# Reordering of the context output projection, modulation-weight steps and first PEER query work across the tensor, scalar and vector engines

A Trainium2 kernel in raw Bass, reviewed for correctness before it was run.

## The reference

~~~python
import math
import jax, jax.numpy as jnp
from jax import lax
import numpy as np
D_MODEL = 1024
BATCH = 1
SEQ = 256
DEPTH = 2
GRID_W = 64
CTX_LEN = 256
N_MIXERS = 2
Q_BLOCK = 128
NORM_EPS = 1e-6
ROPE_THETA = 10000.0
N_MOD = 6
MLA_HEADS = 8
MLA_Q_RANK = 384
MLA_KV_RANK = 256
MLA_NOPE_DIM = 128
MLA_ROPE_DIM = 64
MLA_V_DIM = 128
GQA_HEADS = 8
GQA_KV_HEADS = 2
GQA_GROUP = GQA_HEADS // GQA_KV_HEADS
GQA_HEAD_DIM = 128
PEER_HEADS = 8
PEER_N_KEYS = 128
PEER_N_EXPERTS = PEER_N_KEYS * PEER_N_KEYS
PEER_KEY_DIM = 256
PEER_HALF_DIM = PEER_KEY_DIM // 2
PEER_TOPK = 16
PEER_CHUNK = 128
kernel_name = 'hybrid_mla_gqa_peer_dit'
def rmsnorm(x, g):
    xf = x.astype(jnp.float32)
    y = xf * lax.rsqrt(jnp.mean(xf * xf, axis=-1, keepdims=True) + NORM_EPS)
    return (y * g.astype(jnp.float32)).astype(x.dtype)
def modulate(h, shift, scale):
    return h * (1 + scale) + shift
def axial_rope_tables(n_tokens, rot_dim, dtype):
    rows = n_tokens // GRID_W
    row = jnp.repeat(jnp.arange(rows, dtype=jnp.float32), GRID_W)
    col = jnp.tile(jnp.arange(GRID_W, dtype=jnp.float32), rows)
    d_axis = rot_dim // 2
    inv_freq = ROPE_THETA ** (-jnp.arange(0, d_axis, 2, dtype=jnp.float32) / d_axis)
    ang_r = row[:, None] * inv_freq
    ang_c = col[:, None] * inv_freq
    ang = jnp.concatenate([ang_r, ang_r, ang_c, ang_c], axis=-1)
    return jnp.cos(ang).astype(dtype), jnp.sin(ang).astype(dtype)
def apply_axial_rope(x, cos, sin):
    a1, a2, b1, b2 = jnp.split(x, 4, axis=-1)
    rot = jnp.concatenate([-a2, a1, -b2, b1], axis=-1)
    return x * cos + rot * sin
def sweep_query_blocks(fn, *qs):
    b, n = qs[0].shape[:2]
    nb = n // Q_BLOCK
    blocks = tuple(jnp.swapaxes(q.reshape((b, nb, Q_BLOCK) + q.shape[2:]), 0, 1) for q in qs)
    out = lax.map(lambda args: fn(*args), blocks)
    out = jnp.swapaxes(out, 0, 1)
    return out.reshape((b, n) + out.shape[3:])
def mla_project(h, w_in, q_norm, w_uq, kv_norm, w_ukv):
    b, n, _ = h.shape
    a = h @ w_in
    cq, ckv, k_rope = jnp.split(a, [MLA_Q_RANK, MLA_Q_RANK + MLA_KV_RANK], axis=-1)
    q = (rmsnorm(cq, q_norm) @ w_uq).reshape(b, n, MLA_HEADS, MLA_NOPE_DIM + MLA_ROPE_DIM)
    kv = (rmsnorm(ckv, kv_norm) @ w_ukv).reshape(b, n, MLA_HEADS, MLA_NOPE_DIM + MLA_V_DIM)
    q_nope, q_rope = jnp.split(q, [MLA_NOPE_DIM], axis=-1)
    k_nope, v = jnp.split(kv, [MLA_NOPE_DIM], axis=-1)
    return q_nope, q_rope, k_nope, k_rope, v
def mla_attend(q_n, q_r, k_n, k_r, v):
    scale = 1.0 / math.sqrt(MLA_NOPE_DIM + MLA_ROPE_DIM)
    s = (jnp.einsum('bqhd,bkhd->bhqk', q_n, k_n, preferred_element_type=jnp.float32)
         + jnp.einsum('bqhd,bkd->bhqk', q_r, k_r, preferred_element_type=jnp.float32))
    p = jax.nn.softmax(s * scale, axis=-1).astype(v.dtype)
    return jnp.einsum('bhqk,bkhd->bqhd', p, v)
def mla_mixer(h, hc, w_in, q_norm, w_uq, kv_norm, w_ukv, w_o, need_ctx):
    b, n, _ = h.shape
    cos, sin = axial_rope_tables(n, MLA_ROPE_DIM, h.dtype)
    qn, qr, kn, kr, v = mla_project(h, w_in, q_norm, w_uq, kv_norm, w_ukv)
    qr = apply_axial_rope(qr, cos[:, None, :], sin[:, None, :])
    kr = apply_axial_rope(kr, cos, sin)
    qn_c, qr_c, kn_c, kr_c, v_c = mla_project(hc, w_in, q_norm, w_uq, kv_norm, w_ukv)
    kn_all = jnp.concatenate([kn_c, kn], axis=1)
    kr_all = jnp.concatenate([kr_c, kr], axis=1)
    v_all = jnp.concatenate([v_c, v], axis=1)
    y = sweep_query_blocks(lambda a, r: mla_attend(a, r, kn_all, kr_all, v_all), qn, qr)
    y = y.reshape(b, n, MLA_HEADS * MLA_V_DIM) @ w_o
    y_c = None
    if need_ctx:
        y_c = mla_attend(qn_c, qr_c, kn_c, kr_c, v_c).reshape(b, hc.shape[1], MLA_HEADS * MLA_V_DIM) @ w_o
    return y, y_c
def gqa_project(h, w_qkv, q_norm, k_norm):
    b, n, _ = h.shape
    q, k, v = jnp.split(h @ w_qkv, [GQA_HEADS * GQA_HEAD_DIM, (GQA_HEADS + GQA_KV_HEADS) * GQA_HEAD_DIM], axis=-1)
    q = rmsnorm(q.reshape(b, n, GQA_KV_HEADS, GQA_GROUP, GQA_HEAD_DIM), q_norm)
    k = rmsnorm(k.reshape(b, n, GQA_KV_HEADS, GQA_HEAD_DIM), k_norm)
    v = v.reshape(b, n, GQA_KV_HEADS, GQA_HEAD_DIM)
    return q, k, v
def gqa_attend(q, k, v):
    scale = 1.0 / math.sqrt(GQA_HEAD_DIM)
    s = jnp.einsum('bqgrd,bkgd->bgrqk', q, k, preferred_element_type=jnp.float32)
    p = jax.nn.softmax(s * scale, axis=-1).astype(v.dtype)
    return jnp.einsum('bgrqk,bkgd->bqgrd', p, v)
def gqa_mixer(h, hc, w_qkv, q_norm, k_norm, w_o, need_ctx):
    b, n, _ = h.shape
    cos, sin = axial_rope_tables(n, GQA_HEAD_DIM, h.dtype)
    q, k, v = gqa_project(h, w_qkv, q_norm, k_norm)
    q = apply_axial_rope(q, cos[:, None, None, :], sin[:, None, None, :])
    k = apply_axial_rope(k, cos[:, None, :], sin[:, None, :])
    q_c, k_c, v_c = gqa_project(hc, w_qkv, q_norm, k_norm)
    k_all = jnp.concatenate([k_c, k], axis=1)
    v_all = jnp.concatenate([v_c, v], axis=1)
    y = sweep_query_blocks(lambda qb: gqa_attend(qb, k_all, v_all), q)
    y = y.reshape(b, n, GQA_HEADS * GQA_HEAD_DIM) @ w_o
    y_c = None
    if need_ctx:
        y_c = gqa_attend(q_c, k_c, v_c).reshape(b, hc.shape[1], GQA_HEADS * GQA_HEAD_DIM) @ w_o
    return y, y_c
def peer_ffn(h, w_query, sub_k1, sub_k2, u_tab, v_tab):
    b, n, d = h.shape
    nt = b * n
    t = h.reshape(nt, d)
    q = (t @ w_query).reshape(nt, PEER_HEADS, 2, PEER_HALF_DIM)
    s1 = jnp.einsum('thd,hkd->thk', q[:, :, 0], sub_k1, preferred_element_type=jnp.float32)
    s2 = jnp.einsum('thd,hkd->thk', q[:, :, 1], sub_k2, preferred_element_type=jnp.float32)
    v1, i1 = lax.top_k(s1, PEER_TOPK)
    v2, i2 = lax.top_k(s2, PEER_TOPK)
    cand = (v1[..., :, None] + v2[..., None, :]).reshape(nt, PEER_HEADS, PEER_TOPK * PEER_TOPK)
    cand_idx = (i1[..., :, None] * PEER_N_KEYS + i2[..., None, :]).reshape(nt, PEER_HEADS, PEER_TOPK * PEER_TOPK)
    top_s, top_pos = lax.top_k(cand, PEER_TOPK)
    expert_idx = jnp.take_along_axis(cand_idx, top_pos, axis=-1)
    gates = jax.nn.softmax(top_s, axis=-1).astype(h.dtype)
    def chunk(args):
        tc, ec, gc = args
        a = jax.nn.gelu(jnp.einsum('td,thkd->thk', tc, u_tab[ec]), approximate=False)
        return jnp.einsum('thk,thkd->td', gc * a, v_tab[ec])
    nc = nt // PEER_CHUNK
    out = lax.map(chunk, (t.reshape(nc, PEER_CHUNK, d),
                          expert_idx.reshape(nc, PEER_CHUNK, PEER_HEADS, PEER_TOPK),
                          gates.reshape(nc, PEER_CHUNK, PEER_HEADS, PEER_TOPK)))
    return out.reshape(b, n, d)
def setup_inputs(seed: int = 0) -> dict:
    key = jax.random.key(seed)
    ks = jax.random.split(key, 64)
    counter = [0]
    def nrm(shape, scale):
        k = ks[counter[0]]
        counter[0] += 1
        return jax.random.normal(k, shape, jnp.float32) * scale
    def gain(n):
        return 1.0 + nrm((n,), 0.02)
    d = D_MODEL
    inp = {
        'x': nrm((BATCH, SEQ, d), 1.0),
        'c': nrm((BATCH, d), 1.0),
        'ctx': nrm((BATCH, CTX_LEN, d), 1.0),
        'c_ctx': nrm((d,), 1.0),
    }
    for i in range(DEPTH):
        pre = 'l%d_' % i
        inp[pre + 'ada_w'] = nrm((d, N_MOD * d), 0.5 * d ** -0.5)
        inp[pre + 'ada_b'] = nrm((N_MOD * d,), 0.01)
        inp[pre + 'norm_mix'] = gain(d)
        inp[pre + 'norm_ffn'] = gain(d)
        if i % N_MIXERS == 0:
            inp[pre + 'mla_w_in'] = nrm((d, MLA_Q_RANK + MLA_KV_RANK + MLA_ROPE_DIM), d ** -0.5)
            inp[pre + 'mla_q_norm'] = gain(MLA_Q_RANK)
            inp[pre + 'mla_w_uq'] = nrm((MLA_Q_RANK, MLA_HEADS * (MLA_NOPE_DIM + MLA_ROPE_DIM)), MLA_Q_RANK ** -0.5)
            inp[pre + 'mla_kv_norm'] = gain(MLA_KV_RANK)
            inp[pre + 'mla_w_ukv'] = nrm((MLA_KV_RANK, MLA_HEADS * (MLA_NOPE_DIM + MLA_V_DIM)), MLA_KV_RANK ** -0.5)
            inp[pre + 'mla_w_o'] = nrm((MLA_HEADS * MLA_V_DIM, d), (MLA_HEADS * MLA_V_DIM) ** -0.5)
        else:
            inp[pre + 'gqa_w_qkv'] = nrm((d, (GQA_HEADS + 2 * GQA_KV_HEADS) * GQA_HEAD_DIM), d ** -0.5)
            inp[pre + 'gqa_q_norm'] = gain(GQA_HEAD_DIM)
            inp[pre + 'gqa_k_norm'] = gain(GQA_HEAD_DIM)
            inp[pre + 'gqa_w_o'] = nrm((GQA_HEADS * GQA_HEAD_DIM, d), (GQA_HEADS * GQA_HEAD_DIM) ** -0.5)
        inp[pre + 'peer_w_query'] = nrm((d, PEER_HEADS * PEER_KEY_DIM), d ** -0.5)
        inp[pre + 'peer_k1'] = nrm((PEER_HEADS, PEER_N_KEYS, PEER_HALF_DIM), PEER_HALF_DIM ** -0.5)
        inp[pre + 'peer_k2'] = nrm((PEER_HEADS, PEER_N_KEYS, PEER_HALF_DIM), PEER_HALF_DIM ** -0.5)
        inp[pre + 'peer_u'] = nrm((PEER_N_EXPERTS, d), d ** -0.5)
        inp[pre + 'peer_v'] = nrm((PEER_N_EXPERTS, d), 1.0)
    inp['norm_out'] = gain(d)
    return inp
def reference(x, c, ctx, c_ctx,
              l0_ada_w, l0_ada_b, l0_norm_mix, l0_norm_ffn,
              l0_mla_w_in, l0_mla_q_norm, l0_mla_w_uq, l0_mla_kv_norm, l0_mla_w_ukv, l0_mla_w_o,
              l0_peer_w_query, l0_peer_k1, l0_peer_k2, l0_peer_u, l0_peer_v,
              l1_ada_w, l1_ada_b, l1_norm_mix, l1_norm_ffn,
              l1_gqa_w_qkv, l1_gqa_q_norm, l1_gqa_k_norm, l1_gqa_w_o,
              l1_peer_w_query, l1_peer_k1, l1_peer_k2, l1_peer_u, l1_peer_v,
              norm_out):
    layers = [
        dict(ada_w=l0_ada_w, ada_b=l0_ada_b, norm_mix=l0_norm_mix, norm_ffn=l0_norm_ffn,
             mixer=(l0_mla_w_in, l0_mla_q_norm, l0_mla_w_uq, l0_mla_kv_norm, l0_mla_w_ukv, l0_mla_w_o),
             peer=(l0_peer_w_query, l0_peer_k1, l0_peer_k2, l0_peer_u, l0_peer_v)),
        dict(ada_w=l1_ada_w, ada_b=l1_ada_b, norm_mix=l1_norm_mix, norm_ffn=l1_norm_ffn,
             mixer=(l1_gqa_w_qkv, l1_gqa_q_norm, l1_gqa_k_norm, l1_gqa_w_o),
             peer=(l1_peer_w_query, l1_peer_k1, l1_peer_k2, l1_peer_u, l1_peer_v)),
    ]
    mixers = (mla_mixer, gqa_mixer)
    xc = ctx
    for i in range(DEPTH):
        p = layers[i]
        need_ctx = i < DEPTH - 1
        mod = jax.nn.silu(c) @ p['ada_w'] + p['ada_b']
        mod_c = jax.nn.silu(c_ctx) @ p['ada_w'] + p['ada_b']
        sh_a, sc_a, g_a, sh_f, sc_f, g_f = [m[:, None, :] for m in jnp.split(mod, N_MOD, axis=-1)]
        csh_a, csc_a, cg_a, csh_f, csc_f, cg_f = jnp.split(mod_c, N_MOD, axis=-1)
        h = modulate(rmsnorm(x, p['norm_mix']), sh_a, sc_a)
        hc = modulate(rmsnorm(xc, p['norm_mix']), csh_a, csc_a)
        y, y_c = mixers[i % N_MIXERS](h, hc, *p['mixer'], need_ctx=need_ctx)
        x = x + g_a * y
        h = modulate(rmsnorm(x, p['norm_ffn']), sh_f, sc_f)
        x = x + g_f * peer_ffn(h, *p['peer'])
        if need_ctx:
            xc = xc + cg_a * y_c
            hc = modulate(rmsnorm(xc, p['norm_ffn']), csh_f, csc_f)
            xc = xc + cg_f * peer_ffn(hc, *p['peer'])
    return rmsnorm(x, norm_out)
_drawn_inputs = setup_inputs
def setup_inputs(seed=0):
    import zlib
    import numpy as np
    out = dict(_drawn_inputs(seed))
    spreads = {}
    factors = {'l0_norm_mix': 4.983,
     'l0_mla_q_norm': 7.521,
     'l0_mla_kv_norm': 4.278,
     'l1_ada_b': 2.704,
     'l1_norm_mix': 8.0,
     'l1_gqa_q_norm': 8.0,
     'l1_gqa_k_norm': 8.0,
     'norm_out': 7.697,
     'l1_norm_ffn': 6.757}
    for name, (base, spread) in spreads.items():
        noise = np.random.default_rng([zlib.crc32(name.encode()), seed]).standard_normal(out[name].shape)
        drawn = base * np.exp(spread * noise) if base else spread * noise
        out[name] = __import__('jax').numpy.asarray(drawn.astype(out[name].dtype))
    for name, factor in factors.items():
        out[name] = (out[name] * factor).astype(out[name].dtype)
    return out
~~~

## The kernel before

This version passed the check below.

Parts that the change does not touch are left out, as marked.

~~~python
import math
from contextlib import ExitStack
import numpy as np
import concourse.bass as bass
from concourse import mybir
F32, BF16, U32, I32 = mybir.dt.float32, mybir.dt.bfloat16, mybir.dt.uint32, mybir.dt.int32
ALU = mybir.AluOpType
ACT = mybir.ActivationFunctionType
AX = mybir.AxisListType
P = 128
D = 1024
KD = D // P
CTX, SEQ = 256, 256
TOK = CTX + SEQ
NC = TOK // P
CC = CTX // P
EPS = 1e-6
H = 8
NOPE, ROPE = 128, 64
QR, KVR = 384, 256
KQ, KKV = QR // P, KVR // P
HALF = 384
GKV = 2
NKEY = 128
TOPK = 16
MODW = 6 * D
LAYERS = 2
SH_A, SC_A, G_A, SH_F, SC_F, G_F = range(6)
LAT, CON = 0, 1
NEG = -3.0e38
GRP = 4
NG = TOPK // GRP
RING = TOPK
IN_ROWS = 15
Q = 32
NQ = P // Q
ADA = NQ * 512
ADA_ROUNDS = MODW // ADA
ROUNDS = ((0, 0), (0, 1), (0, 2), (1, 0), (1, 2), (1, 1))
FIRST = H * NC
ORDER = (0, 1, 2, 3, 2, 3)
UNITS = H * len(ORDER)
SLOTS = UNITS * TOPK
GATE_AT, FFN_AT = (8 * TOPK - 4, 20 * TOPK, 40 * TOPK - 4), 11 * TOPK + 4
GQK = 1.0 / math.sqrt(P)
LAT_Q = (6, 7, 4) + (6,) * 5
LAT_K = (7, 6, 4) + (7,) * 5
LAT_T = ((6, 7), (6, 7)) + ((4, 5),) * 6
LAT_O = (6, 6) + (4,) * 6
LAST = (FIRST - 1, UNITS - 1)
LAST_BANKS = (6, 7)
# ... lines 52 to 67 left out
class Kernel:
# ... lines 69 to 71 left out
    def sem(self, name):
        self.names += 1
        handle = self.nc.alloc_semaphore(name=f"{name}_{self.names}")
# ... lines 75 to 86 left out
    def build(self):
        nc = self.nc
        with ExitStack() as ctx:
            self.ctx = ctx
            sb = lambda n, s, d=F32: ctx.enter_context(nc.sbuf_tensor(n, s, d))
# ... lines 92 to 100 left out
            self.bank = [ctx.enter_context(nc.psum_tensor(f"bank{i}", [P, 512], F32)) for i in range(8)]
# ... lines 102 to 123 left out
    def ada_weights(self, layer, i, k):
        return self.dram["ada"][layer, i * KD + k]
    def places(self):
        v = self.view
        A, X, S = self.arena, self.aux, self.small
# ... lines 129 to 223 left out
    def trunk(self):
# ... lines 225 to 231 left out
        rows = [self.aux[:, 6784:7296], self.aux[:, 0:512]]
        rows_late = self.qk[:, 512:1024]
        gains = self.aux[:, 2816:3328]
        rope_rows_ctx = v(self.aux, 3328, CC, 2 * ROPE)
        an_ctx, kr_ctx, junk_ctx = v(self.aux, 512, 2, 2 * HALF), v(self.aux, 2048, 2, ROPE), self.aux[:, 2176:2816]
        an_lat, junk_lat, kr_lat = self.qk[:, 0:768], self.qk[:, 768:1408], v(self.qk, 1408, 2, ROPE)
        qk_ctx = [[self.qk[:, 768 * i + 256 * j:768 * i + 256 * j + 256] for j in range(3)] for i in range(2)]
        probs_ctx, pT_ctx = v(self.aux, 3840, CC, CTX), v(self.aux, 4352, CC, CTX)
        next1 = [self.hT[0][:, :, P * i:P * i + P] for i in range(2)]
        wq_next, keys_next = [v(self.hT_lat_flat, KD * P * i, KD, P) for i in range(2)], v(self.aux, 4352, 2, NKEY)
        qn_lat, qr_lat = [self.qk[:, 512 * i:512 * i + 256] for i in range(2)], [self.qk[:, 512 * i + 256:512 * i + 512] for i in range(2)]
        kn_lat = self.qk[:, 1024:1536]
        h_lat = h[:, CC * D:]
        def slot_at(at):
            return h_lat if at == IN_ROWS else in_arena[:, at, :]
        probs_lat, pT_lat = v(h_lat, 0, 2, TOK), v(h_lat, 1024, NC, 256)
        ssq, var, std, rstd = self.stat
        assq, avar, astd, arstd = self.an_stat
        nmax, nbias, rsum, rinv = self.soft
        Q_BANK, S_BANK = bank[4], bank[5]
        scale = 1.0 / math.sqrt(NOPE + ROPE)
        steps = LAYERS * ADA_ROUNDS * KD
        self.modd = nc.dram_tensor("mod_rows", (2, LAYERS * MODW), F32, kind="Internal").ap()
        M1, M0 = self.M1, self.M0
        def ada_place(n):
            if n < 40:
                return n % 8 if n < 32 else 4 + n % 4
            return (4, 5, 6, 4, 5, 4, 5, 4)[n - 40]
        def ada_slot(n):
            return ada_slots[8 if n > 7 and ada_place(n) == 7 else ada_place(n)]
        def ada_last_use(n):
            return max((m for m in range(n) if ada_place(m) == ada_place(n)), default=None)
        ADA_AFTER = (range(14, 16), range(16, 20), range(20, 24), range(24, 27), range(27, 30), range(30, 32), range(32, 34), range(34, 36),
                     range(36, 38), range(38, 40))
        OUT_AFTER = {6: (0, 1), 7: (2, 3), 8: (4, 5), 9: (6,)}
        def rows_of(r):
            return rows_late if r == len(ROUNDS) - 1 else rows[r % 2]
        def ada_turn(n):
            return sum(1 for m in range(n + 1) if ada_place(m) == ada_place(n))
        ident_loaded, x_ctx_loaded, c_loaded, silu_done, cs_zero, ada_used, gains_loaded, bank_taken, rows_done, stored = (
            sem(n) for n in ("ident_loaded", "x_ctx_loaded", "c_loaded", "silu_done", "cs_zero", "ada_used", "gains_loaded", "bank_taken", "rows_done", "stored"))
        ada_loaded = [sem(f"ada_loaded{i}") for i in range(8)]
        rows_loaded = [sem(f"bias_loaded{i}") for i in range(2)]
        ctx_rows_loaded = sem("ctx_rows_loaded")
        rstd0_done, m_done, m0_copied, x_lat_loaded, nt_moved = (sem(n) for n in ("rstd0_done", "m_done", "m0_copied", "x_lat_loaded", "nt_moved"))
        w_in_loaded = [sem(f"w_in_loaded{i}") for i in range(2)]
        small_loaded, w_uv_loaded, rope_lat_loaded = (sem(n) for n in ("small_loaded", "w_uv_loaded", "rope_lat_loaded"))
        w_o_loaded = [sem(f"w_o_loaded{i}") for i in range(2)]
        head_loaded = [sem(f"head_loaded{i}") for i in range(6)]
        part_loaded = [sem(f"part_loaded{i}") for i in range(4)]
        sq_done, mean_done, sqrt_done, h_ready, nt_done, nt_copied = (
            sem(n) for n in ("sq_done", "mean_done", "sqrt_done", "h_ready", "nt_done", "nt_copied"))
        a_done, asq_done, amean_done, asqrt_done, rstd_done, an_scaled, an_read, at_done, at_copied, v_done, v_copied = (
            sem(n) for n in ("a_done", "asq_done", "amean_done", "asqrt_done", "rstd_done", "an_scaled", "an_read", "at_done", "at_copied", "v_done", "v_copied"))
        qp_done, kp_done, qn_copied, qr_copied, kn_copied, s_done, mx_done, exp_done, p_ready, pt_done, pt_copied, pv_done, o_copied = (
            sem(n) for n in ("qp_done", "kp_done", "qn_copied", "qr_copied", "kn_copied", "s_done", "mx_done", "softmax_exp_done", "p_ready", "pt_done", "pt_copied", "pv_done", "o_copied"))
        y_done, added, fsq_done, fmean_done, fsqrt_done, hf_ready, ft_done, ft_copied = (
            sem(n) for n in ("y_done", "added", "fsq_done", "fmean_done", "fsqrt_done", "hf_ready", "ft_done", "ft_copied"))
        wq_loaded, next_loaded, evac_done = [sem(f"wq_loaded{i}") for i in range(2)], sem("next_loaded"), sem("evac_done")
        keys_loaded, q_done, q_copied, sc_done, tops_done, later_copied, later_done = (
            sem(n) for n in ("keys_loaded", "q_done", "q_copied", "sc_done", "tops_done", "later_copied", "later_done"))
        iota_done, token, idx_ready, top_ready, gate_done = (sem(n) for n in ("iota_done", "token", "idx_ready", "top_ready", "gate_done"))
        gathered = [sem(f"gathered{i}") for i in range(16)]
        slots_free, dots_done, gelu_done, gate_ready, gid_done, diag_ready, acc_free = (
            sem(n) for n in ("slots_free", "dots_done", "gelu_done", "gate_ready", "gid_done", "diag_ready", "acc_free"))
        chain, warmed, part_used, acc_copied, closed, half_summed, half_added, rows_turned = (
            sem(n) for n in ("chain", "warmed", "part_used", "acc_copied", "closed", "half_summed", "half_added", "rows_turned"))
        kv_loaded, gqa_loaded, rows1_loaded = (
            sem(n) for n in ("kv_loaded", "gqa_loaded", "rows1_loaded"))
# ... lines 301 to 317 left out
        THIRD = 2 * H + 2
# ... lines 319 to 360 left out
        G_Y = (4, 5)
        LATE_S = (4, 7)
        RAW = (0, 1, 2, "q0", 3, "q1", "l0", "l1")
        RAW_COUNT = (1, 2, 3, 4, 5, 6, 8, 9)
        RAW_BANK = (6, 6, 6, 4, 6, 5, 7, 1)
        TURN_BANK = (7, 7, 7, 0, 7, 1, 6, 0)
        MIX_TO = (0, P, 0, 3 * P)
# ... lines 368 to 376 left out
        with nc.Block() as block:
            @block.sync
            def _(sp):
                def ada(n):
                    last = ada_last_use(n)
                    if last is not None:
# ... lines 383 to 396 left out
                for n in range(2):
                    ada(n)
                sp.dma_start(x[:, 0:CC], d["tokens"][:, 0:CC]).then_inc(x_ctx_loaded, 16)
                sp.dma_start(ident[:], d["ident"]).then_inc(ident_loaded, 16)
                for n in range(2, 8):
                    ada(n)
                for i in range(2):
                    sp.dma_start(self.w_in[i], d["w_in"][i].rearrange("p (k n) -> p k n", k=KD)).then_inc(w_in_loaded[i], 16)
# ... lines 405 to 407 left out
                for n in range(8, 10):
                    ada(n)
                sp.dma_start(self.w_uv, d["w_uv"]).then_inc(w_uv_loaded, 16)
                head(0, False)
                head(1, False)
                sp.dma_start(x[:, CC:], d["tokens"][:, CC:]).then_inc(x_lat_loaded, 16)
                for n in range(10, 14):
                    ada(n)
                head(2, False)
                head(3, False)
                for n in range(14, 32):
                    if n == 15:
                        sp.wait_ge(nt_done, 2 * CC)
                    ada(n)
                    if n >= 20 and n % 3 == 2 and (n - 20) // 3 + 4 < H:
                        sp.wait_ge(kp_done, (n - 20) // 3 + 1)
                        head((n - 20) // 3 + 4, False)
                for i in range(4):
                    sp.wait_ge(ada_used, 25 + i)
                    sp.dma_start(self.w_o_first[:, 2 * i:2 * i + 2, :], d["w_o0"][:, 2 * i:2 * i + 2, :]).then_inc(w_o_loaded[i // 2], 16)
                    ada(32 + i)
                sp.wait_ge(at_done, 2 * CC)
                sp.wait_ge(asq_done, 2 * CC)
                job(0)
                for n in range(36, 40):
                    ada(n)
                sp.wait_ge(kp_done, 7)
                head(0, True)
                sp.wait_ge(kp_done, 8)
                head(1, True)
                for n in range(40, 43):
                    ada(n)
                sp.wait_ge(qr_copied, H)
                sp.dma_start(self.rope_cols, d["rope_cols"][:, CTX:]).then_inc(rope_lat_loaded, 16)
                sp.wait_ge(pv_done, H)
                sp.dma_start(keys_next, self.keys_of_job(0, 1)).then_inc(next_loaded, 16)
                for n in range(43, 45):
                    ada(n)
                sp.wait_ge(ada_used, 43)
                for side in range(2):
                    sp.dma_start(wq_next[side], self.w_query_tiles(0, 2 + side)).then_inc(next_loaded, 16)
                for n in range(45, steps):
                    ada(n)
                sp.wait_ge(stored, 16 * NQ * LAYERS * ADA_ROUNDS)
                sp.dma_start(self.rope_rows, d["rope_rows"][:, CC:]).then_inc(rope_lat_loaded, 16)
                for j in range(2, 7):
# ... lines 454 to 528 left out
            def _(pool):
# ... lines 530 to 559 left out
                for n in range(SLOTS):
# ... lines 561 to 597 left out
                    elif pos < 6:
                        pool.wait_ge(ada_used, max(m for m in range(steps) if ada_place(m) == pos) + 1)
                    elif pos == 6:
                        pool.wait_ge(kp_done, H)
# ... lines 602 to 610 left out
            def _(pe):
                def ada(n):
                    pe.wait_ge(ada_loaded[ada_place(n)], 16 * ada_turn(n))
                    if n % KD == 0 and n:
# ... lines 615 to 704 left out
                for n in range(6):
                    ada(n)
                pe.wait_ge(ident_loaded, 16)
                pe.wait_ge(h_ready, 1)
                transposes(0, h, (bank[5], bank[6]), nt_done)
                ada(6)
                pe.wait_ge(h_ready, 2)
                transposes(1, h, (bank[7], bank[4]), nt_done)
                ada(7)
                pe.wait_ge(rows_done, 1)
                for j in range(4):
# ... lines 716 to 727 left out
                for n in range(8, 10):
                    ada(n)
                pe.wait_ge(an_read, 1)
                an_transposes(an_ctx[:, 0], (bank[5], bank[6]))
                for n in range(10, 12):
                    ada(n)
                pe.wait_ge(w_uv_loaded, 16)
                pe.wait_ge(at_copied, 6)
# ... lines 736 to 739 left out
                for n in range(12, 14):
                    ada(n)
                pe.wait_ge(at_copied, 12)
                value_rows(1, 0, bank[3])
# ... lines 744 to 768 left out
                            at = t * 256 + c * P
                            last = nc.tensor.transpose(bank[5][:, at:at + P], probs_ctx[:, c, t * P:(t + 1) * P], ident[:])
                    last.then_inc(pt_done, 1)
                def ctx_values(u):
                    pe.wait_ge(pt_copied, u + 1)
                    if u:
                        pe.wait_ge(o_copied, u)
                    for t in range(CC):
                        last = nc.tensor.matmul(bank[6][:, u % 2 * 256:u % 2 * 256 + 256], V[:, t, u * P:(u + 1) * P], pT_ctx[:, t, :], start=(t == 0), stop=(t == CC - 1))
                    last.then_inc(pv_done, 1)
                def out_head(c, hd, banks):
                    pe.wait_ge(o_copied, hd + 1)
                    pe.wait_ge(w_o_loaded[hd // 4], 32)
                    for n in range(2):
                        last = nc.tensor.matmul(banks[n][:], hT_at(hd, c * P, P), self.w_o_first[:, hd, n * 512:(n + 1) * 512], start=(hd == 0), stop=(hd == H - 1))
                        if c == 0 and hd == H - 1:
                            last.then_inc(y_done, 1)
                    if c and hd % 2:
                        last.then_inc(y_done, 1)
                ctx_proj(0)
                for u in range(H + 2):
                    if u < H:
                        ctx_scores(u)
                    if u + 1 < H:
                        ctx_proj(u + 1)
                    if 1 <= u <= H:
                        ctx_transposes(u - 1)
                    if u >= 2:
                        ctx_values(u - 2)
                    if u in OUT_AFTER:
                        for hd in OUT_AFTER[u]:
                            out_head(0, hd, (bank[4], bank[7]))
                    for n in ADA_AFTER[u]:
                        ada(n)
                out_head(0, H - 1, (bank[4], bank[7]))
                pe.wait_ge(silu_done, 2)
                for n in range(40, 43):
                    ada(n)
                pe.wait_ge(hf_ready, 1)
                transposes(0, h, (bank[6], bank[7]), ft_done)
                pe.wait_ge(ft_copied, 2)
                first_query(0, 0)
                pe.wait_ge(keys_loaded, 16)
                pe.wait_ge(q_copied, 1)
                score(0, self.keys).then_inc(sc_done, 1)
                for n in range(43, 45):
                    ada(n)
                for hd in range(4):
                    out_head(1, hd, (bank[6], bank[7]))
                first_query(1, 0)
                for n in range(45, 47):
                    ada(n)
                for hd in range(4, H):
                    out_head(1, hd, (bank[6], bank[7]))
                pe.wait_ge(q_copied, 2)
                pe.wait_ge(tops_done, 1)
                score(1, keys_next).then_inc(sc_done, 1)
                ada(47)
                def lat():
                    yield 1
                    pe.wait_ge(h_ready, 3)
                    transposes(2, h, (bank[6], bank[7]), nt_done)
                    yield 3
                    pe.wait_ge(h_ready, 4)
                    pe.wait_ge(nt_copied, 16)
                    transposes(3, h, (bank[6], bank[7]), nt_done)
                    yield 4
                    pe.wait_ge(nt_copied, 24)
                    in_half(2, 0, bank[6])
                    yield 5
                    in_half(2, 1, bank[7])
                    yield 9
                    pe.wait_ge(an_scaled, 6)
                    an_transposes(an_lat, (bank[6], bank[7]))
                    yield 10
                    pe.wait_ge(at_copied, 18)
                    in_half(3, 0, bank[6])
                    yield 11
                    in_half(3, 1, bank[7])
                    yield 15
                    pe.wait_ge(an_scaled, 8)
                    an_transposes(an_lat, (bank[6], bank[7]))
                    yield 17
                    pe.wait_ge(at_copied, 24)
                    value_rows(2, 0, bank[6])
                    value_rows(2, 1, bank[7])
                    yield 19
                    pe.wait_ge(v_copied, 6)
                    value_rows(3, 0, bank[6])
                    value_rows(3, 1, bank[7])
                    def q_of(hd):
                        if hd == 1:
# ... lines 861 to 1156 left out
                def combine(n, g):
# ... lines 1158 to 1161 left out
                    for half in range(2):
                        k = g * GRP + 2 * half
                        s = n * TOPK + k
                        if n % H == 0 and k == 0:
# ... lines 1166 to 1168 left out
                            elif n == 0:
                                pe.wait_ge(bank_taken, LAYERS * ADA_ROUNDS)
                        first = n % H == 0 and k == 0
                        if half and closes(n, g):
# ... lines 1173 to 1236 left out
            def _(act):
# ... lines 1238 to 1324 left out
                def ffn_norm(c, i=None):
# ... lines 1326 to 1329 left out
                    nc.scalar.activation(std[:, c:c + 1], var[:, c:c + 1], ACT.Sqrt).then_inc(fsqrt_done, 1)
                def first_queries(e, c, layer=0):
                    act.wait_ge(q_done, 32 * layer + 2 * c + e + 1 + 2 * (c and layer))
                    if c and layer:
# ... lines 1334 to 1381 left out
                    for k in range(GRP):
                        last = nc.scalar.mul(self.gid[:, k, :], self.ident2, self.gate[:, m % 4, g * GRP + k:g * GRP + k + 1])
                    last.then_inc(gid_done, 1)
                def copy_closed(n):
                    act.wait_ge(slots_free, (n * TOPK + TOPK // 2) // 2)
                    for r in range(2):
                        for m in range(2):
                            nc.scalar.copy(evac_stage(n // H)[r][:, 512 * m:512 * m + 512], bank[2 * r + m][:]).then_inc(acc_copied, 1)
                def group(n, g):
                    for part, (lo, hi) in enumerate(group_parts(n, g)):
                        count = parts_ahead(n, g) + part + 1
                        if n in LAST and g == NG // 2 and part == 1:
                            copy_closed(n)
                        ks = slice(g * GRP + lo, g * GRP + hi)
                        act.wait_ge(dots_done, count)
                        nc.scalar.activation(self.w[:, n % 2, ks], self.a[:, n % 2, ks], ACT.Gelu).then_inc(gelu_done, 1)
                        act.wait_ge(gelu_done, count)
                        act.wait_ge(gid_done, n * NG + g + 1)
                        for k in range(g * GRP + lo, g * GRP + hi):
                            s = n * TOPK + k
                            if s >= 8:
                                act.wait_ge(slots_free, (s - 8) // 2 + 1)
                            nc.scalar.mul(self.dg[:, s % 8, :], self.gid[:, k % GRP, :], self.w[:, n % 2, k:k + 1]).then_inc(diag_ready, 1)
                    if g + 1 < NG:
                        if n or g:
                            gated_identities(n, g + 1)
                    elif n + 1 < UNITS and not start_of(n) and not start_of(n + 1):
                        gated_identities(n + 1, 0)
                warm_sqrt()
                ffn_norm(0)
                row_copies(0, (bank[6], bank[7]), ft_done, ft_copied, 0)
                act.wait_ge(rows_done, LAYERS * ADA_ROUNDS - 1)
                first_queries(0, 0)
                first_rows(1, 1)
                first_queries(1, 0)
                gates(0)
                first_rows(1, 2)
                act.wait_ge(stored, 16 * NQ * (LAYERS * ADA_ROUNDS - 1))
                gated_identities(0, 0)
                group(0, 0)
                ffn_norm(1)
                warm_gelu()
                row_copies(1, (bank[6], bank[7]), ft_done, ft_copied, 2)
                first_queries(0, 1)
                def lat():
                    lower = bank[6], bank[7]
                    yield 2
                    first_copies(2, lower, range(KD))
                    yield 4
                    first_copies(3, lower, range(KD))
                    for c, at in ((2, 7), (3, 13)):
                        yield at
                        if c == 3:
                            act.wait_ge(at_done, 6)
                        else:
                            act.wait_ge(stored, 16 * NQ * LAYERS * ADA_ROUNDS)
                        an_squares(c, lower, junk_lat)
                        yield at + 1
                        an_sqrt(c)
                        warm_gelu()
                        yield at + 2
                        if c == 3:
                            act.wait_ge(at_done, 6)
                        an_scale(c, an_lat, lower)
                        yield at + 3
                        for j in range(6):
                            act.wait_ge(at_done, 2 * c + j // 3 + 1)
                            src, dst = bank[6 + j // 3][:, (j % 3) * P:(j % 3 + 1) * P], cT[:, j, c * P:(c + 1) * P]
                            if j < 5:
                                nc.scalar.mul(dst, src, self.gcol[:, j:j + 1]).then_inc(at_copied, 1)
                            else:
                                nc.scalar.copy(dst, src).then_inc(at_copied, 1)
# ... lines 1454 to 1640 left out
                def second_layer():
# ... lines 1642 to 1660 left out
                    row_copies(2, (bank[2], bank[3]), ft_done, ft_copied, 8)
                    first_queries(0, 0, 1)
                    turned_copies(6)
                    raw_squares(7)
                    first_queries(1, 0, 1)
                    raw_sqrt(7)
                    gates(FIRST, False)
# ... lines 1668 to 1689 left out
                for n in range(UNITS):
# ... lines 1691 to 1694 left out
                    for g in range(NG):
# ... lines 1696 to 1700 left out
                        if start_of(n):
                            if g == 0:
                                first_queries(1, 1)
                                copy_first_later(0)
                                gated_identities(n, 1)
# ... lines 1706 to 1713 left out
                        elif n == FIRST + 1:
                            if g == 0:
                                third_queries()
                            if g == 1:
                                copy_later(1)
                                first_queries(0, 1, 1)
                                first_queries(1, 1, 1)
                                copy_first_later(1)
                                copy_queries(THIRD + 1)
# ... lines 1723 to 1734 left out
            def _(dve):
                count = [0]
                def link(ins):
                    count[0] += 1
                    ins.then_inc(chain, 1)
                    dve.wait_ge(chain, count[0])
                def ada_rows(r):
                    at = rows_of(r)
                    dve.wait_ge(rows_loaded[r % 2], 16 * NQ * (r // 2 + 1))
# ... lines 1744 to 1795 left out
                link(nc.vector.tensor_tensor(self.ident2, ident[:, 0:64], ident[:, 64:P], ALU.add))
                ada_rows(0)
                dve.wait_ge(m_done, 1)
                columns = bank[1][:].rearrange("p (j s n) -> p j s n", j=4, s=4)[:, :, :, 0:4]
# ... lines 1800 to 1817 left out
                            nc.vector.tensor_scalar(dst, src, self.gcol[:, j:j + 1], None, ALU.mult).then_inc(at_copied, 1)
                        else:
                            nc.vector.tensor_copy(dst, src).then_inc(at_copied, 1)
                def rotate(dst, b, hd):
                    dve.wait_ge(qn_copied, hd + 1)
                    nc.vector.tensor_tensor(dst, b[:, 256:512], self.rope_cols, ALU.mult).then_inc(qr_copied, 1)
                def ctx_maxima(u):
                    dve.wait_ge(s_done, u + 1)
                    at = slice(2 * u, 2 * u + 2)
                    link(nc.vector.tensor_reduce(nmax[:, at], bank[3][:].rearrange("p (c n) -> p c n", c=CC), AX.X, ALU.max, negate=True))
                    nc.vector.tensor_scalar(nbias[:, at], nmax[:, at], scale, None, ALU.mult).then_inc(mx_done, 1)
                def normalise(hd, probs, width):
                    dve.wait_ge(exp_done, 2 * hd + 2)
                    i = 2 * (hd % H)
                    link(nc.vector.reciprocal(rinv[:, i:i + 2], rsum[:, i:i + 2]))
                    nc.vector.tensor_tensor(probs, probs, rinv[:, i:i + 2].unsqueeze(2).broadcast_to([P, 2, width]), ALU.mult).then_inc(p_ready, 1)
                def ctx_out(u):
                    dve.wait_ge(pv_done, u + 1)
                    nc.vector.tensor_copy(hT_at(u, 0, CTX), bank[6][:, u % 2 * 256:u % 2 * 256 + 256]).then_inc(o_copied, 1)
                rotate(qk_ctx[0][1], bank[1], 0)
                for u in range(H + 2):
                    if 1 <= u <= H:
                        normalise(u - 1, probs_ctx, CTX)
                    if u < H:
                        ctx_maxima(u)
                    for r in range(1, LAYERS * ADA_ROUNDS - 2):
                        if u == (0, 1, 3, 6)[r]:
                            ada_rows(r)
                    if u + 1 < H:
                        if u:
                            dve.wait_ge(s_done, u)
                        rotate(qk_ctx[(u + 1) % 2][1], bank[1], u + 1)
                    if u >= 2:
                        ctx_out(u - 2)
                ada_rows(LAYERS * ADA_ROUNDS - 2)
                def add_half(c, n, b, gate_row, done, value):
                    dve.wait_ge(done, value)
                    xs = x[:, c, 512 * n:512 * n + 512]
                    link(nc.vector.tensor_tensor(b[:], b[:], gate_row[:, 512 * n:512 * n + 512], ALU.mult))
                    link(nc.vector.tensor_tensor(xs, xs, b[:], ALU.add))
                def add_mix(c, banks, gate_row, done, waits):
                    for n in range(2):
                        add_half(c, n, banks[n], gate_row, done, waits[n])
                    dve.sem_inc(added, 1)
                def ffn_rstd(c, i=None):
                    i = c if i is None else i
                    dve.wait_ge(fsq_done, i + 1)
                    nc.vector.tensor_scalar(var[:, c:c + 1], ssq[:, c:c + 1], 1.0 / D, EPS, ALU.mult, ALU.add).then_inc(fmean_done, 1)
                    dve.wait_ge(fsqrt_done, i + 1)
                    link(nc.vector.reciprocal(rstd[:, c:c + 1], std[:, c:c + 1]))
                def top16(out_v, out_i, src, work):
                    link(nc.vector.max(out_v[:, 0:8], src))
                    link(nc.vector.max_index(out_i[:, 0:8], out_v[:, 0:8], src))
                    link(nc.vector.match_replace(work, out_v[:, 0:8], src, NEG))
                    link(nc.vector.max(out_v[:, 8:16], work))
                    link(nc.vector.max_index(out_i[:, 8:16], out_v[:, 8:16], work))
                def tops(m, side, src):
                    e = entry(m)
                    top16(e[:, 16 * side:16 * side + 16], e[:, 32 + 16 * side:48 + 16 * side].bitcast(U32), src, self.tmp)
                def tops_now(m, side, ci):
                    tops(m + 8 * ci, side, S_BANK[:, (2 * side + ci) * NKEY:(2 * side + ci + 1) * NKEY])
                def choose(m, stage):
                    e = entry(m)
                    if stage == 1:
                        val = v(e, 0, 2, TOPK)
                        link(nc.vector.tensor_copy(self.indf, v(e, 32, 2, TOPK, dtype=U32)))
                        link(nc.vector.tensor_tensor(self.C, val[:, 0, :].unsqueeze(2).broadcast_to([P, TOPK, TOPK]),
                                                     val[:, 1, :].unsqueeze(1).broadcast_to([P, TOPK, TOPK]), ALU.add))
                        both = self.C.rearrange("p a b -> p (a b)")
# ... lines 1887 to 1910 left out
                        js = slice(8 * half, 8 * half + 8)
                        if half:
                            link(nc.vector.match_replace(both, self.top[:, 0:8], both, NEG))
                        link(nc.vector.max(self.top[:, js], both))
                        link(nc.vector.max_index(self.pos[:, js], self.top[:, js], both))
                        link(nc.vector.tensor_scalar(self.posi[:, 0, js], self.pos[:, js], 4, None, ALU.logical_shift_right))
                        link(nc.vector.tensor_scalar(self.posi[:, 1, js], self.pos[:, js], TOPK - 1, None, ALU.bitwise_and))
                        link(nc.vector.tensor_tensor(self.OH8, self.posi[:, :, js].unsqueeze(3).broadcast_to(shape),
                                                     self.iota.unsqueeze(1).unsqueeze(1).broadcast_to(shape), ALU.is_equal))
                        link(nc.vector.tensor_tensor(self.OH8, self.OH8, self.indf.unsqueeze(2).broadcast_to(shape), ALU.mult))
                        link(nc.vector.tensor_reduce(self.sel[:, :, js], self.OH8, AX.X, ALU.add))
                        link(nc.vector.scalar_tensor_tensor(out=self.idx[:, m % 4, js], in0=self.sel[:, 0, js], scalar=float(NKEY), in1=self.sel[:, 1, js],
                                                            op0=ALU.mult, op1=ALU.add))
                        dve.sem_inc(idx_ready, 1)
                    link(nc.vector.tensor_scalar(self.nb, self.top[:, 0:1], -1.0, None, ALU.mult))
                    dve.sem_inc(top_ready, 1)
                def finish_gates(m):
                    dve.wait_ge(gate_done, m + 1)
                    link(nc.vector.reciprocal(self.er, self.es))
                    link(nc.vector.tensor_scalar(self.gate[:, m % 4, :], self.gate[:, m % 4, :], self.er, None, ALU.mult))
                    dve.sem_inc(gate_ready, 1)
                def dots(n, g, ks):
                    for o in ks:
                        k = g * GRP + o
                        s = n * TOPK + k
                        at, c = self.place[s], chunk_of(n)
                        dve.wait_ge(gathered[at], 16 * self.turn[s])
                        last = nc.vector.tensor_tensor_reduce(
                            out=slot_at(at)[:, 0:D], in0=slot_at(at)[:, 0:D], in1=h[:, c * D:(c + 1) * D], scale=1.0, scalar=0.0,
                            op0=ALU.mult, op1=ALU.add, accum_out=self.a[:, n % 2, k:k + 1])
                        if o + 1 in [hi for _, hi in group_parts(n, g)]:
                            last.then_inc(dots_done, 1)
                dve.wait_ge(ctx_rows_loaded, 48)
                add_mix(0, (bank[4], bank[7]), self.mix_rows[:, 0], y_done, (1, 2))
                ffn_rstd(0)
                norm_rows(0, self.mix_rows[:, 1], self.gate_f, hf_ready)
                first_mean(1)
                dve.wait_ge(sc_done, 1)
                for side in range(2):
                    tops_now(0, side, 0)
                dve.sem_inc(tops_done, 1)
                dve.wait_ge(stored, 16 * NQ * (LAYERS * ADA_ROUNDS - 1))
                choose_first(0)
                first_rstd(1)
                finish_gates(0)
                dots(0, 0, range(GRP))
                ada_rows(LAYERS * ADA_ROUNDS - 1)
                add_mix(1, (bank[6], bank[7]), self.mix_rows[:, 0], y_done, (6, 6))
                ffn_rstd(1)
                norm_rows(1, self.mix_rows[:, 1], self.gate_f, hf_ready)
                def add_output(e, stage, other):
                    c = ORDER[e]
                    for m in range(2):
                        dve.wait_ge(slots_free, (e + 1) * H * TOPK // 2) if m else dve.wait_ge(closed, 2 * e + 2)
                        dve.wait_ge(acc_copied, 4 * e + 2 * m + 2)
                        part, even = stage[:, 512 * m:512 * m + 512], other[:, 512 * m:512 * m + 512]
                        link(nc.vector.tensor_tensor(part[0:64], bank[m][64:P, :], even[0:64], ALU.add))
                        link(nc.vector.tensor_tensor(part[64:P], bank[2 + m][0:64, :], even[64:P], ALU.add))
                    dve.sem_inc(acc_free, 1)
                    if e % 2 == 0:
                        dve.wait_ge(rows_spread, (1, 5, 7)[e // 2])
                    link(nc.vector.tensor_tensor(stage, stage, self.gate_f, ALU.mult))
                    link(nc.vector.tensor_tensor(x[:, c, :], x[:, c, :], stage, ALU.add))
                    dve.sem_inc(evac_done, 1)
                def add_last_half(e):
                    c = ORDER[e]
                    for m in range(2):
                        b, cols = bank[LAST_BANKS[m]], slice(512 * m, 512 * m + 512)
                        dve.wait_ge(slots_free, (e + 1) * H * TOPK // 2) if m else dve.wait_ge(half_summed, e // NC + 1)
# ... lines 1980 to 2253 left out
def rope_tables(rot):
    rows = SEQ // 64
    row, col = np.repeat(np.arange(rows), 64), np.tile(np.arange(64), rows)
# ... lines 2257 to 2264 left out
def kernel(**inputs):
# ... lines 2266 to 2282 left out
    arrays = {
        "c_cols": np.stack([g["c"][0], g["c_ctx"]]).reshape(2, KD, P).transpose(2, 1, 0),
        "tokens": np.concatenate([g["ctx"][0], g["x"][0]]).reshape(NC, P, D).transpose(1, 0, 2),
        "ident": np.eye(P, dtype=np.float32),
        "ada": np.stack([g[f"l{i}_ada_w"].reshape(KD, P, ADA_ROUNDS, ADA).transpose(2, 0, 1, 3).reshape(-1, P, ADA) for i in range(LAYERS)]),
        "ada_b": np.stack([g[f"l{i}_ada_b"] for i in range(LAYERS)]),
        "gains": np.stack([np.concatenate([g[f"l{i}_norm_ffn"], g[f"l{i}_norm_mix"]]).reshape(NQ, 512) for i in range(LAYERS)]),
        "w_in": tiles(np.concatenate([w_in, swap(w_in[:, QR + KVR:], ROPE // 4)], axis=1)).reshape(P, KD, 2, HALF).transpose(2, 0, 1, 3).reshape(2, P, KD * HALF),
        "rope_rows": np.concatenate([cos, sin], axis=1).reshape(NC, P, 2 * ROPE).transpose(1, 0, 2),
# ... lines 2292 to 2300 left out
        "gain_g": np.concatenate([g["l1_gqa_q_norm"], g["l1_gqa_k_norm"]])[None],
        "keys": np.stack([np.stack([g[f"l{i}_peer_k1"], g[f"l{i}_peer_k2"]], axis=1).transpose(0, 3, 1, 2).reshape(H, P, 2 * NKEY) for i in range(LAYERS)]),
        "w_query": np.stack([g[f"l{i}_peer_w_query"].reshape(KD, P, 2 * H, P).transpose(2, 1, 0, 3).reshape(2 * H, P, KD * P) for i in range(LAYERS)]),
        "norm_out": g["norm_out"][None],
    }
    for i in range(LAYERS):
        arrays[f"uv{i}"] = np.concatenate([g[f"l{i}_peer_u"], g[f"l{i}_peer_v"]], axis=1)
    arrays = {k: np.ascontiguousarray(a) for k, a in arrays.items()}
    nc = bacc.Bacc("TRN2", target_bir_lowering=False, num_devices=1)
    dram = {k: nc.dram_tensor(f"in_{k}", a.shape, mybir.dt.from_np(a.dtype), kind="ExternalInput").ap() for k, a in arrays.items()}
    dram["uv"] = [dram[f"uv{i}"] for i in range(LAYERS)]
    out = nc.dram_tensor("out", (1, SEQ, D), F32, kind="ExternalOutput").ap()
    Kernel(nc, dram, out).build()
# ... lines 2314 to 2316 left out
~~~

## The change

The change shortens the path from the context attention to the first expert gathers. The tensor engine finishes the output projection of token chunk 0 inside the attention loop, so the vector engine can add it to the residual before it takes the modulation rows of round 4. The remaining modulation steps fill the gaps around the feed-forward transposes and the first scores. Chunk 1's projection runs in one piece, and the second head's first query moves behind it, with its scalar-engine copy moved to match.

~~~diff
--- before.py
+++ after.py
@@ -262,9 +262,9 @@
         def ada_last_use(n):
             return max((m for m in range(n) if ada_place(m) == ada_place(n)), default=None)
         ADA_AFTER = (range(14, 16), range(16, 20), range(20, 24), range(24, 27), range(27, 30), range(30, 32), range(32, 34), range(34, 36),
                      range(36, 38), range(38, 40))
-        OUT_AFTER = {6: (0, 1), 7: (2, 3), 8: (4, 5), 9: (6,)}
+        OUT_AFTER = {6: (0, 1), 7: (2, 3), 8: (4, 5), 9: (6, 7)}
         def rows_of(r):
             return rows_late if r == len(ROUNDS) - 1 else rows[r % 2]
         def ada_turn(n):
             return sum(1 for m in range(n + 1) if ada_place(m) == ada_place(n))
@@ -799,32 +799,29 @@
                         for hd in OUT_AFTER[u]:
                             out_head(0, hd, (bank[4], bank[7]))
                     for n in ADA_AFTER[u]:
                         ada(n)
-                out_head(0, H - 1, (bank[4], bank[7]))
                 pe.wait_ge(silu_done, 2)
                 for n in range(40, 43):
                     ada(n)
                 pe.wait_ge(hf_ready, 1)
                 transposes(0, h, (bank[6], bank[7]), ft_done)
+                ada(43)
                 pe.wait_ge(ft_copied, 2)
                 first_query(0, 0)
                 pe.wait_ge(keys_loaded, 16)
                 pe.wait_ge(q_copied, 1)
                 score(0, self.keys).then_inc(sc_done, 1)
-                for n in range(43, 45):
+                for n in range(44, 46):
                     ada(n)
-                for hd in range(4):
+                for hd in range(H):
                     out_head(1, hd, (bank[6], bank[7]))
+                for n in range(46, steps):
+                    ada(n)
                 first_query(1, 0)
-                for n in range(45, 47):
-                    ada(n)
-                for hd in range(4, H):
-                    out_head(1, hd, (bank[6], bank[7]))
                 pe.wait_ge(q_copied, 2)
                 pe.wait_ge(tops_done, 1)
                 score(1, keys_next).then_inc(sc_done, 1)
-                ada(47)
                 def lat():
                     yield 1
                     pe.wait_ge(h_ready, 3)
                     transposes(2, h, (bank[6], bank[7]), nt_done)
@@ -1412,11 +1409,11 @@
                 row_copies(0, (bank[6], bank[7]), ft_done, ft_copied, 0)
                 act.wait_ge(rows_done, LAYERS * ADA_ROUNDS - 1)
                 first_queries(0, 0)
                 first_rows(1, 1)
-                first_queries(1, 0)
                 gates(0)
                 first_rows(1, 2)
+                first_queries(1, 0)
                 act.wait_ge(stored, 16 * NQ * (LAYERS * ADA_ROUNDS - 1))
                 gated_identities(0, 0)
                 group(0, 0)
                 ffn_norm(1)
@@ -1848,9 +1845,8 @@
                             dve.wait_ge(s_done, u)
                         rotate(qk_ctx[(u + 1) % 2][1], bank[1], u + 1)
                     if u >= 2:
                         ctx_out(u - 2)
-                ada_rows(LAYERS * ADA_ROUNDS - 2)
                 def add_half(c, n, b, gate_row, done, value):
                     dve.wait_ge(done, value)
                     xs = x[:, c, 512 * n:512 * n + 512]
                     link(nc.vector.tensor_tensor(b[:], b[:], gate_row[:, 512 * n:512 * n + 512], ALU.mult))
@@ -1941,8 +1937,9 @@
                         if o + 1 in [hi for _, hi in group_parts(n, g)]:
                             last.then_inc(dots_done, 1)
                 dve.wait_ge(ctx_rows_loaded, 48)
                 add_mix(0, (bank[4], bank[7]), self.mix_rows[:, 0], y_done, (1, 2))
+                ada_rows(LAYERS * ADA_ROUNDS - 2)
                 ffn_rstd(0)
                 norm_rows(0, self.mix_rows[:, 1], self.gate_f, hf_ready)
                 first_mean(1)
                 dve.wait_ge(sc_done, 1)
~~~

## The check

The check is the build for the chip, then a run in the instruction-level simulator with its race detector on. The run must end, and the outputs must be finite and agree with the reference within bounds. The ways it can end:

A. it passes
B. a data race: two accesses to the same memory (SBUF, PSUM or DRAM) that nothing orders, a PSUM bank conflict among them
C. a semaphore race: a wait that different increments can meet, or an increment or clear that is not ordered with a wait and can change what the wait sees
D. deadlock or hang: instructions wait on each other for ever, whether the build finds the cycle, the simulator stops, or the run times out
E. NaN or inf turns up in an output or on the way
F. wrong values: finite, but they differ from the reference by more than the check allows
G. a read of memory that was never written or still holds another tile's data, or an access out of bounds
H. the build refuses the kernel: no space, an operand or instruction that the hardware rules do not allow, or a check of the builder such as low-precision accumulation
I. the chip stops the program with an error

## The review, before the run

With `ADA = 2048`, `ADA_ROUNDS` is 3, so there are 6 rounds and `steps` is 48. Round 4 is steps 32..39 and round 5 is steps 40..47.

**Chunk 0 projection.** `OUT_AFTER[9]` is now `(6, 7)`. Head 7 waits for `o_copied` 8, which comes from `ctx_out(7)` at u = 9. That follows `ctx_values(7)`, which the tensor engine issues before the `OUT_AFTER` loop. The vector engine's earlier `ada_rows(3)` at u = 6 needs steps up to 31, issued at u = 5. There is no cycle. `y_done` is still 2 after chunk 0 and 3, 4, 5, 6 after chunk 1's odd heads, matching `(1, 2)` and `(6, 6)`.

**`ada_rows(4)` behind `add_mix(0)`.** `add_mix(0)` needs `y_done` 1 and 2, now issued before steps 38 and 39, so the tensor engine does not wait for round 4 there. Step 40 opens a round and should wait for `bank_taken` 5 in the unshown part of `ada`. That increment comes from `ada_rows(4)`, which needs step 39, its own `rows_loaded` wait and earlier vector work. `hf_ready` 1 still follows `ada_rows(4)`.

The new edge is `dve.wait_ge(ctx_rows_loaded, 48)` ahead of `ada_rows(4)`. If the queue that issues those three loads first waits for `rows_done` 5 or the round-4 store, the engines lock. The rows are layer 0's gate, scale and shift, in rounds 1 and 2, so the data does not need round 4. The scalar engine's explicit `rows_done` 5 wait would be redundant if round 4 always preceded `hf_ready`, which suggests the rounds were meant to be separable. The issue order is not shown, so this place deserves the least trust.

**Newly concurrent work.** `added` 1 no longer implies that round 4 was taken. `ffn_norm(0)` may overlap `ada_rows(4)`, which touches `aux[:, 6784:7296]`, `gains` and the modulation bank. The square reads `x` and most likely writes its discard into `h`. An alias with `gains` would be a race. The query copies stay behind `act.wait_ge(rows_done, LAYERS * ADA_ROUNDS - 1)`.

**Weight slots.** Places for 40..47 are 4,5,6,4,5,4,5,4. Loads 43, 44, 45, 46, 47 need `ada_used` 41, 42, 44, 45, 46. The tensor engine keeps numeric order, so each turn count still holds. Load 43 does not depend on `ft_copied` or the scores, so the early `ada(43)` cannot block. `wq_next` waits for `ada_used` 43, and its next overwrite, by `first_copies`, follows the scalar engine's `q_done` 2 wait.

**Banks 4 to 7.** Chunk 1's projection writes banks 6 and 7 after `ft_copied` 2. Bank 4 is read by `add_mix(0)` before `hf_ready` 1, so `first_query(0, 0)` is safe. `first_query(1, 0)` follows `q_copied` 1. Score 1 still waits for `q_copied` 2 and `tops_done` 1. No accumulation group is opened over another in the same bank, which is the `has_written` danger described on the Trainium skill's "PSUM — Partial Sum Buffer" page.

**Scalar-engine move.** `gates(0)` needs `top_ready`, hence `sc_done` 1, `q_copied` 1 and the round-4 store. None of these needs the second query. `first_rows(1, 2)` depends on the earlier `first_mean(1)`. `first_queries(1, 0)` then waits for `q_done` 2, which the tensor engine reaches after steps 46 and 47 with no wait on the scalar engine beyond `q_copied` 1.

**Lost implications.** `ada_used` 48, `rows_done` 6 and `stored` for 6 rounds used to imply that score 1 was finished. They gate arena slot 4, `rope_rows` and `junk_lat`. Slot 4 was a weight slot, and `junk_lat` in `qk` overlaps `rows_late`. The location of `rope_rows` is unseen, so an alias with `keys_next` cannot be fully excluded. `y_done` 5 and 6 no longer imply the second query, but `add_mix(1)` does not touch its operands.

**Numerics.** Every sum keeps its order and operands.

Chances: A 0.67, B 0.11, C 0.02, D 0.15, E 0.01, F 0.02, G 0.01, H 0.01, I 0.00.
Forecast: A

## The result

The version failed with a data race.

~~~text
RaceCondition: Single-core race (core 0)
WRITE(h) without proper synchronization with prior op READ(h) which is PE instruction #389, but this WRITE is only synchronized with PE instructions through #384.
Prior Instruction I-4971 :  PE Matmult wait:S[ada_loaded7_18]>=96 out=[dt.float32@bank0_set:[[512, 32], [1, 512]]] in=[dt.float32@h_set:[[4096, 128], [1, 512]], dt.float32@aux_set+3808:[[7296, 128], [1, 32]]] start_tensor_calc=False stop_tensor_calc=True tile_size=(128, 32) tile_position=(0, 0) 
Current Instruction I-10316 : ACT Activation wait:S[added_75]>=1 out=[dt.float32@h_set:[[4096, 128], [1, 1024]], dt.float32@small_set+296:[[704, 128], [1, 1]]] in=[dt.float32@x_set:[[4096, 128], [1, 1024]], 0, 1, 0] func=ActivationFunctionType.Square  update:S[fsq_done_76]++1
~~~

## The repair

A later version passed the same check. Against the failing version:

~~~diff
--- before.py
+++ after.py
@@ -1399,18 +1399,19 @@
                             if s >= 8:
                                 act.wait_ge(slots_free, (s - 8) // 2 + 1)
                             nc.scalar.mul(self.dg[:, s % 8, :], self.gid[:, k % GRP, :], self.w[:, n % 2, k:k + 1]).then_inc(diag_ready, 1)
                     if g + 1 < NG:
                         if n or g:
                             gated_identities(n, g + 1)
                     elif n + 1 < UNITS and not start_of(n) and not start_of(n + 1):
                         gated_identities(n + 1, 0)
                 warm_sqrt()
+                act.wait_ge(ada_used, KD * (LAYERS * ADA_ROUNDS - 1))
                 ffn_norm(0)
                 row_copies(0, (bank[6], bank[7]), ft_done, ft_copied, 0)
                 act.wait_ge(rows_done, LAYERS * ADA_ROUNDS - 1)
                 first_queries(0, 0)
                 first_rows(1, 1)
                 gates(0)
                 first_rows(1, 2)
                 first_queries(1, 0)
                 act.wait_ge(stored, 16 * NQ * (LAYERS * ADA_ROUNDS - 1))
~~~

## Why

**The message names two accesses.** The prior read is a matmul that waits for `ada_loaded7` to reach 96. That semaphore belongs to place 7, and each turn adds 16, so 96 is turn 6. By `n % 8 if n < 32 else 4 + n % 4`, place 7 serves steps 7, 15, 23, 31, 35 and 39, so turn 6 is step 39, the last step of round 4. `stop_tensor_calc=True` agrees. The matmul streams its weights from the first 512 columns of `h`.

From step 8 on, place 7 no longer uses its own slot: `ada_slots[8 if n > 7 and ada_place(n) == 7 else ada_place(n)]`. The tool shows that slot 8 lies in `h`.

The current write is the `Square` of `ffn_norm(0)`. It waits for `added` 1, increments `fsq_done`, and writes the first 1024 columns of `h`, chunk 0.

**What used to order them.** Two separate orderings existed.

- `out_head(0, H - 1, (bank[4], bank[7]))` stood after the attention loop, behind steps 38 and 39 on the tensor engine. Only head 7 increments `y_done` for chunk 0, on both of its matmuls. `add_mix(0)` waits for 1 and 2 before `dve.sem_inc(added, 1)`, so `added` 1 implied step 39.
- `ada_rows(LAYERS * ADA_ROUNDS - 2)` stood before `add_mix(0)` on the vector engine, and it takes the sums that step 39 completes. The wait inside it is in the omitted lines.

**What the change did.** It removed both. With `9: (6, 7)`, head 7 runs in trip u = 9 before `for n in ADA_AFTER[u]` issues steps 38 and 39. `ada_rows(4)` moved behind `add_mix(0)`. By this account either move alone would have left one ordering standing (not run separately).

The order is now head 7, `y_done` 2, `added` 1, `Square` into `h`, while step 39 may still be waiting for its load. The instruction numbers fit. If #384 is head 7's last matmul and each step has `NQ` = 4 matmuls, step 38 is #385 to #388 and step 39 begins at #389. That assignment is inferred, because the body of the tensor engine's `ada` is not printed.

**The repair.** `act.wait_ge(ada_used, KD * (LAYERS * ADA_ROUNDS - 1))` waits for 8 × 5 = 40 used steps, that is steps 0 to 39, before `ffn_norm(0)`. This is a real ordering, so it cures the race. It also covers the load of tile 39, since the matmul waits for that load.

It did not lock in the check, and the printed lines show no cycle. On the tensor engine, steps 38 and 39 come right after head 7. The slot of load 39 was last used by step 35, the previous user of place 7, and the printed waits ahead of that load on the sync queue, such as those on `at_done` and `asq_done`, belong to earlier work. None of these needs `ffn_norm(0)`.

That line is the whole repair. Both reorderings stay, and the repaired version passed. So the `ctx_rows_loaded` wait that now stands ahead of `ada_rows(4)` and the moved queries cause no failure in this check.

**Not settled.** The report does not show whether the simulated values were already wrong, because it shows only the missing ordering.

## On a chip

Yes, it could do harm: if the `Square` lands after the load of tile 39 has begun to arrive and before step 39 streams that tile, up to half of that weight tile is replaced by squares of `x`, and the modulation values of round 4 come out wrong. If the tensor engine reads first, or the load overwrites the squares, nothing is lost, so the harm depends on when the tile's load arrives. This rests on the code and on the Trainium skill's "Trainium Architecture — The Big Picture", which says that engines run in parallel and that unsynchronised access to the same memory is a real hazard; no chip run is shown.

## The review in hindsight

The review forecast A and gave B 0.11. It came close: "`added` 1 no longer implies that round 4 was taken", and "The square reads `x` and most likely writes its discard into `h`. An alias with `gains` would be a race."

The step that failed was the list of what `h` could collide with. It held only the operands of `ada_rows(4)` and left out those of the tensor engine's own round-4 steps. The review had noted that `y_done` is now issued before steps 38 and 39, but did not ask what those steps read. Under "Weight slots" it listed the places for 40 to 47 only.

The definition of `ada_slots` is omitted, yet two printed lines point to `h`. `ada_slots[8 if n > 7 and ada_place(n) == 7 else ada_place(n)]` sends step 39 to a ninth slot. `if n == 15:` followed by `sp.wait_ge(nt_done, 2 * CC)` makes the first load into that slot wait until both context chunks of `h` have been transposed, which fits a slot that reuses those bytes. Step 39 read beside `ffn_norm(0)`'s write would then have been the first suspect.

## What to carry to other kernels

When a producer's signal moves ahead of other work on the same engine, list every instruction it used to imply, and check the operands of each against what the newly released engine writes. Two orderings can guard one buffer, so a change that moves both needs that check even if each move looks harmless alone. An odd wait before a load, such as one for a transpose of another tensor, often marks memory used for two purposes. Follow such a borrowed buffer to its last borrower before letting its owner write again.
